# A change to a kernel

A Trainium2 kernel in raw Bass. Each change is traced through the code before it is run; then its result is given, and at the end why.

## The inputs

From the reference program:

~~~python
D_MODEL = 1024
BATCH = 1
SEQ = 256
DEPTH = 4
N_MIXERS = 3
N_MLA = (DEPTH + 2) // 3
N_MOBA = (DEPTH + 1) // 3
N_SSD = DEPTH // 3
NORM_EPS = 1e-6
NEG_INF = -1e30
MAX_POS_OFFSET = 4096
MLA_HEADS = 16
MLA_Q_RANK = 256
MLA_KV_RANK = 256
MLA_NOPE = 128
MLA_ROPE = 64
MLA_V = 128
ROPE_BASE = 10000.0
ATTN_QBLOCK = 128
MOBA_HEADS = 8
MOBA_HEAD_DIM = D_MODEL // MOBA_HEADS
MOBA_BLOCK = 256
MOBA_TOPK = 3
MOBA_QCHUNK = 16
REL_BUCKETS = 32
REL_MAX_DIST = 128
SSD_INNER = 2 * D_MODEL
SSD_HEAD_DIM = 64
SSD_HEADS = SSD_INNER // SSD_HEAD_DIM
SSD_GROUPS = 2
SSD_HEADS_PER_GROUP = SSD_HEADS // SSD_GROUPS
SSD_STATE = 128
SSD_CONV = 4
SSD_CONV_DIM = SSD_INNER + 2 * SSD_GROUPS * SSD_STATE
SSD_IN_DIM = SSD_INNER + SSD_CONV_DIM + SSD_HEADS
SSD_CHUNK = 128
MLP_HIDDEN = 4 * D_MODEL
kernel_name = 'hybrid_mla_moba_ssd_trunk'
~~~

The reference program's inputs, by name, type and shape:

~~~text
x: float32 [1, 256, 1024]
positions: int32 [1, 256]
norm_mix: float32 [4, 1024]
norm_mlp: float32 [4, 1024]
norm_final: float32 [1024]
rel_bias: float32 [32, 8]
mla_w_in: float32 [2, 1024, 576]
mla_q_norm: float32 [2, 256]
mla_w_uq: float32 [2, 256, 3072]
mla_kv_norm: float32 [2, 256]
mla_w_ukv: float32 [2, 256, 4096]
mla_w_o: float32 [2, 2048, 1024]
moba_w_qkv: float32 [1, 1024, 3072]
moba_w_o: float32 [1, 1024, 1024]
ssd_w_in: float32 [1, 1024, 4640]
ssd_conv_w: float32 [1, 4, 2560]
ssd_conv_b: float32 [1, 2560]
ssd_dt_bias: float32 [1, 32]
ssd_a_log: float32 [1, 32]
ssd_d: float32 [1, 32]
ssd_norm: float32 [1, 2048]
ssd_w_out: float32 [1, 2048, 1024]
mlp_w1: float32 [4, 1024, 4096]
mlp_w2: float32 [4, 4096, 1024]
~~~

## The kernel

This version passes the check below. Parts that the changes do not touch are left out, as marked.

~~~python
import math
from contextlib import ExitStack
import numpy as np
import concourse.bass as bass
from concourse import mybir
F32 = mybir.dt.float32
F32R = mybir.dt.float32r
I32 = mybir.dt.int32
ALU = mybir.AluOpType
ACT = mybir.ActivationFunctionType
AX = mybir.AxisListType
P = 128
SEQ = 256
T = SEQ // P
DM = 1024
KD = DM // P
# ... lines 17 to 24 left out
AHEAD = 3
MLA_H, NOPE, ROPE, VD, QR, KVR = 16, 128, 64, 128, 256, 256
MLA_GRP = 4
MLA_SCALE = (NOPE + ROPE) ** -0.5
MOBA_H, MOBA_D = 8, 128
MOBA_SCALE = MOBA_D ** -0.5
BUCKETS, MAX_DIST = 32, 128
SSD_IN, SSD_HD, SSD_H, SSD_G, SSD_N, SSD_CONV = 2048, 64, 32, 2, 128, 4
# ... lines 33 to 51 left out
        half = BUCKETS // 2
# ... lines 53 to 58 left out
class Jobs:
    def __init__(self, bank_ready, bank_free):
        self.bank_ready, self.bank_free = bank_ready, bank_free
        self.at = {}
# ... lines 63 to 65 left out
    def add(self, key, bank=None, ready=None, freed=None):
        b = (self.last + 1) % 4 if bank is None else bank
        self.last = b
        if ready is None:
            self.n_ready[b] += 1
            ready = (self.bank_ready[b], self.n_ready[b])
        if freed is None:
            self.n_free[b] += 1
            freed = (self.bank_free[b], self.n_free[b])
        assert key not in self.at, key
        self.at[key] = (b, ready, freed, self.prev_freed[b])
        self.prev_freed[b] = freed
def build(nc, A, out, stages):
    ctx = ExitStack()
    with ctx:
        def sb(name, shape, dt=F32, c=ctx):
            return c.enter_context(nc.sbuf_tensor(name, shape, dt))
        def sem(name):
            return ctx.enter_context(nc.semaphore(name))
# ... lines 85 to 90 left out
        xn = sb("xn", [P, T, DM])
# ... lines 92 to 94 left out
        ident = sb("ident", [P, P])
        mask = sb("mask", [P, 384])
        junk = sb("junk", [P, DM])
# ... lines 98 to 100 left out
        neghalf = sb("neghalf", [P, 4])
        acc = [[ctx.enter_context(nc.psum_tensor(f"acc{t}{h}", [P, 512], F32)) for h in range(2)] for t in range(T)]
        bank = [ctx.enter_context(nc.psum_tensor(f"bank{b}", [P, 512], F32)) for b in range(4)]
        raw_loaded = [sem(f"raw_loaded{s}") for s in range(SLOTS)]
        w_hi_done = [sem(f"w_hi_done{s}") for s in range(SLOTS)]
        w_split = [sem(f"w_split{s}") for s in range(SLOTS)]
        w_used = [sem(f"w_used{s}") for s in range(SLOTS)]
        bank_ready = [sem(f"bank_ready{b}") for b in range(4)]
        bank_free = [sem(f"bank_free{b}") for b in range(4)]
        ident_loaded = sem("ident_loaded")
        mask_loaded = sem("mask_loaded")
        x_loaded = [sem(f"x_loaded{t}") for t in range(T)]
        x_ready = sem("x_ready")
        gain_loaded = sem("gain_loaded")
        ssq_done = sem("ssq_done")
        ms_done = sem("ms_done")
        rstd_done = sem("rstd_done")
        xn_done = sem("xn_done")
        pool_const = sem("pool_const")
        h_hi_done = sem("h_hi_done")
        acc_done = sem("acc_done")
        relu_done = sem("relu_done")
        usq_done = sem("usq_done")
        uhi_done = sem("uhi_done")
        ulo_done = sem("ulo_done")
        out_stored = sem("out_stored")
        dve_seq = sem("dve_seq")
# ... lines 128 to 137 left out
        drow = sb("drow", [ZT, 2])
        drows = sb("drows", [ZT, 2, SSD_HD])
        scol = sb("scol", [P, P + ZT])
# ... lines 141 to 147 stand in the diff
        with ExitStack() as stage:
            relu = sb("relu", [P, 2, 512], F32, stage)
            rsq = sb("rsq", [P, 2, 512], F32, stage)
            uhi = sb("uhi", [P, 2, 2, SEQ], F32R, stage)
# ... lines 152 to 154 left out
        with ExitStack() as stage:
# ... lines 156 to 174 left out
                ang = sb("ang", [P, 4, T, ROPE // 2], F32, mla)
            bias = sb("bias", [P, MOBA_H, 384], F32, stage)
# ... lines 177 to 208 stand in the diff
        mla_sems = {L: {n: sem(f"{n}_{L}") for n in
                        ("c_ssq_done", "c_ms_done", "c_rstd_done", "cn_done", "c_hi_done", "kp_done", "q_roped")}
                    for kind, L, i in stages if kind == "mla"}
        rope_loaded = sem("rope_loaded")
        qkvg_loaded = sem("qkvg_loaded")
        ang_done = sem("ang_done")
        sin_done = sem("sin_done")
        bias_dram = nc.dram_tensor("bias_rows", (MOBA_H, P, 384), F32, kind="Internal").ap()
        rel_loaded = sem("rel_loaded")
        brow_stored = sem("brow_stored")
        bias_loaded = sem("bias_loaded")
        units, first = [], {}
        def unit(key, a, b, *srcs):
            first[key] = len(units)
            units.append((a, b, srcs))
        def rows(w, lo, hi):
            return w[lo:hi, :].rearrange("(k p) n -> p k n", p=P)
        def cols(w, lo, hi):
            return w[:, lo:hi].rearrange("(k p) n -> p k n", p=P)
        def used(key):
            return w_used[first[key] % SLOTS], first[key] // SLOTS + 1
        jobs = Jobs(bank_ready, bank_free)
# ... lines 231 to 243 left out
        def plan_attn(L, heads, piece, w_o):
            for h in range(heads + 1):
# ... lines 246 to 251 left out
                    jobs.add(("O", L, h - 1))
                last = heads // 2 - 1
# ... lines 254 to 260 stand in the diff
                     cols(A["mla_w_uq"][i], MLA_GRP * (NOPE + ROPE) * g, MLA_GRP * (NOPE + ROPE) * (g + 1)))
                jobs.add(("qpe", L, g))
# ... lines 263 to 302 left out
        def plan_ssd(L):
            w = A["ssd_w_in"][0]
# ... lines 305 to 341 stand in the diff
        stage_unit = {}
        for j, (kind, L, i) in enumerate(stages):
# ... lines 344 to 354 left out
        for j, (kind, L, i) in enumerate(stages):
# ... lines 356 to 368 left out
        def open_job(te, key):
            b, _, _, before = jobs.at[key]
            if before:
                te.wait_ge(*before)
            return bank[b]
        def job_ready(eng, key):
            eng.wait_ge(*jobs.at[key][1])
            return bank[jobs.at[key][0]]
        def ready(key):
            return jobs.at[key][1][0]
        def freed(key):
            return jobs.at[key][2][0]
        def job_copied(eng, key):
            eng.wait_ge(*jobs.at[key][2])
        split_to = {"act": 0, "dve": 0}
        def act_splits(act, key, ahead=AHEAD):
            while split_to["act"] < min(first.get(key, key) + ahead + 1, len(units)):
                n = split_to["act"]
                s, k = n % SLOTS, n // SLOTS
                e = units[n][0] * units[n][1]
                act.wait_ge(raw_loaded[s], raw_count[n])
                if k:
                    act.wait_ge(w_used[s], k)
                nc.scalar.activation(whi[:, s, :e], raw[:, s, :e], ACT.Copy).then_inc(w_hi_done[s], 1)
                split_to["act"] += 1
        def dve_splits(dve, key, ahead=AHEAD):
            while split_to["dve"] < min(first.get(key, key) + ahead + 1, len(units)):
                n = split_to["dve"]
                s, k = n % SLOTS, n // SLOTS
                e = units[n][0] * units[n][1]
                dve.wait_ge(w_hi_done[s], k + 1)
                nc.vector.tensor_tensor(wlo[:, s, :e], raw[:, s, :e], whi[:, s, :e].bitcast(F32),
                                        ALU.subtract).then_inc(w_split[s], 1)
                split_to["dve"] += 1
        dve_count = [0]
        def link(dve, ins):
            dve_count[0] += 1
            ins.then_inc(dve_seq, 1)
            dve.wait_ge(dve_seq, dve_count[0])
# ... lines 408 to 413 left out
        def tok(t):
            return slice(t * P, (t + 1) * P)
# ... lines 416 to 510 left out
        def pe_tr(te, j, t, halves=(0, 1)):
# ... lines 512 to 518 left out
        def tile_ready(te, j, t, halves=(0, 1)):
# ... lines 520 to 529 left out
        def pe_channels(te, ps, key, width, parts=None):
# ... lines 531 to 576 left out
        def pe_out(te, key, lhs, first_unit, last_unit, tiles=range(T)):
# ... lines 578 to 584 left out
        def pe_out_last(te, keys, lhs, lhs_ready, j, begun=False):
# ... lines 586 to 628 left out
        acc_rounds, rounds = {}, 0
        for j, (kind, L, i) in enumerate(stages):
# ... lines 631 to 679 left out
        for kind, L, i in stages:
# ... lines 681 to 963 left out
        def dve_mla(dve, j, L, i):
# ... lines 965 to 981 left out
            for t in range(T):
                src = ps[:, t * ROPE:(t + 1) * ROPE].unsqueeze(1)
# ... lines 984 to 1021 left out
        def act_moba_piece(act, L, h):
# ... lines 1023 to 1032 left out
            nc.scalar.activation(kT[:, h % 2, 0, :], ps[:, SEQ:2 * SEQ], ACT.Copy).then_inc(freed(key), 1)
# ... lines 1034 to 1052 left out
        def pe_bias(te):
# ... lines 1054 to 1056 left out
            nc.tensor.matmul(ps[0:MOBA_H, 0:384], relx[:], onehot[:], start=True, stop=True).then_inc(ready("bias"), 1)
        def dve_bias(dve):
            ps = job_ready(dve, "bias")
            nc.vector.tensor_copy(biasrow[:], ps[0:MOBA_H, 0:384]).then_inc(freed("bias"), 1)
        def pool_bias_store(pool):
            job_copied(pool, "bias")
            pool.dma_start(bias_dram, biasrow[:].unsqueeze(1).to_broadcast([MOBA_H, P, 384])).then_inc(brow_stored, 16)
        def pool_bias_load(pool, j):
            pool.wait_ge(brow_stored, 16)
            wait_x(pool, j, T - 1)
            for dst, off, n in ((bias[:, :, P:3 * P], P - 1, 2 * P), (bias[:, :, 0:P], 2 * P - 1, P)):
# ... lines 1068 to 1073 stand in the diff
                pe_channels(te, open_job(te, key), key, units[first[key]][1])
            pe_first_channels(te, j, ["dt", ("cv", 0)])
            te.wait_ge(ssd_loaded, 96)
            te.wait_ge(drows_done, 1)
            ps = open_job(te, "scol")
# ... lines 1079 to 1093 stand in the diff
                    te.wait_ge(silu_done, 2)
                    ps = open_job(te, "cb")
                    for g in range(SSD_G):
                        for c in range(T):
                            i = g * T + c
# ... lines 1099 to 1157 stand in the diff
                    te.wait_ge(glo_done, n + 1)
# ... lines 1159 to 1165 stand in the diff
            v = dtv[0:SSD_H]
            act_splits(act, "dt")
            act.wait_ge(ssd_loaded, 96)
            nc.scalar.activation(headc[:, 2:3], headc[:, 1:2], ACT.Exp).then_inc(da_done, 1)
            act.wait_ge(dt_abs, 1)
            nc.scalar.activation(v[:, EXP, :], v[:, U, :], ACT.Exp, scale=-1.0).then_inc(dt_exp, 1)
            act.wait_ge(dt_u, 1)
            nc.scalar.activation(v[:, LN, :], v[:, U, :], ACT.Ln).then_inc(dt_ln, 1)
            ps = job_ready(act, "scol")
            nc.scalar.activation(scol[:, 0:116], ps[:, 0:116], ACT.Copy)
# ... lines 1176 to 1184 stand in the diff
                s = n % 2
                if n >= 2:
                    act.wait_ge(silu_done, n - 1)
                nc.scalar.activation(cvin[:, s, :, SSD_CONV - 1:], ps[:].rearrange("p (i n) -> p i n", i=2), ACT.Copy)
                for i in range(2):
                    tile = 16 + 2 * n + i if n < 2 else 2 * (n - 2) + i
                    ins = nc.scalar.activation(cacc[:, s, i, :], ps[:, i * SEQ:(i + 1) * SEQ], ACT.Identity,
                                               bias=scol[:, 80 + tile:81 + tile], scale=scol[:, 60 + tile:61 + tile])
# ... lines 1193 to 1220 stand in the diff
                for i in range(2):
# ... lines 1222 to 1256 stand in the diff
            nc.vector.tensor_copy(drows[:], drow[:].unsqueeze(2).to_broadcast([ZT, 2, SSD_HD])).then_inc(drows_done, 1)
            nc.vector.memset(cvin[:, :, :, 0:SSD_CONV - 1], 0.0)
            dve_splits(dve, "dt")
            ps = job_ready(dve, "dt")
            nc.vector.tensor_scalar(v[:, DT, :], ps[0:SSD_H, 0:SEQ], headc[:, 0:1], None, ALU.add).then_inc(freed("dt"), 1)
# ... lines 1262 to 1272 left out
            link(dve, nc.vector.tensor_tensor(v[:, LN, :], v[:, LN, :], v[:, DEC, :], ALU.add))
            link(dve, nc.vector.tensor_tensor(v[:, LN, :], v[:, LN, :], v[:, DD, :], ALU.mult))
            link(dve, nc.vector.tensor_tensor(v[:, LN, :], v[:, LN, :], v[:, EXP, :], ALU.mult))
            nc.vector.scalar_tensor_tensor(out=v[:, DTO, :], in0=v[:, DT, :], scalar=0.0, in1=v[:, LN, :], op0=ALU.max,
                                           op1=ALU.add).then_inc(dt_out, 1)
            dve.wait_ge(dt_out, 1)
            dve.wait_ge(da_done, 1)
            link(dve, nc.vector.tensor_scalar(v[:, DD, :], v[:, DTO, :], headc[:, 2:3], -1.0, ALU.mult, ALU.mult))
            for c in range(T):
                ins = nc.vector.tensor_tensor_scan(v[:, ACS, tok(c)], ones[0:SSD_H, :].to_broadcast([SSD_H, P]), v[:, DD, tok(c)], 0.0, ALU.mult,
                                                   ALU.add)
            ins.then_inc(acs_done, 1)
            def conv(n):
                dve_splits(dve, ("cv", n))
                job_copied(dve, ("cv", n))
                s = n % 2
                for tap in range(SSD_CONV - 2, -1, -1):
                    for i in range(2):
                        tile = 16 + 2 * n + i if n < 2 else 2 * (n - 2) + i
                        ins = nc.vector.scalar_tensor_tensor(out=cacc[:, s, i, :], in0=cvin[:, s, i, tap:tap + SEQ],
                                                             scalar=scol[:, 20 * tap + tile:20 * tap + tile + 1],
                                                             in1=cacc[:, s, i, :], op0=ALU.mult, op1=ALU.add)
# ... lines 1295 to 1328 stand in the diff
                    tile = 2 * n + i
# ... lines 1330 to 1337 stand in the diff
                dve.wait_ge(ghi_done, n + 1)
                for i in range(2):
                    ins = nc.vector.scalar_tensor_tensor(out=glo[:, n % 2, i, :], in0=gy[:, n % 2, i, :],
                                                         scalar=scol[:, 100 + 2 * n + i:101 + 2 * n + i],
                                                         in1=ghi[:, n % 2, i, :].bitcast(F32), op0=ALU.mult,
                                                         op1=ALU.subtract)
                ins.then_inc(glo_done, 1)
            def mean_square(g):
# ... lines 1346 to 1447 stand in the diff
            for t in range(T):
                ins = nc.vector.tensor_scalar(ang[:, 0, t, :], invf[:], pos_f[:, t:t + 1], None, ALU.mult)
            link(dve, ins)
# ... lines 1451 to 1461 left out
        def act_angles(act):
            act.wait_ge(ang_done, 1)
            nc.scalar.activation(csn[:, :, 1, 0, :], ang[:, 2], ACT.Sin, scale=-1.0).then_inc(sin_done, 1)
# ... lines 1465 to 1469 left out
        def _(sp):
            def gains(j):
# ... lines 1472 to 1475 left out
                if j == NN - 1:
                    src = A["norm_final"].unsqueeze(0)
                else:
                    kind, L, _ = stages[j]
                    src = A["norm_mlp" if kind == "mlp" else "norm_mix"][L:L + 1, :]
                sp.dma_start(gbc[:], src.to_broadcast([P, DM])).then_inc(gain_loaded, 16)
            sp.dma_start(x[:, 0, :], A["x"][0, tok(0), :]).then_inc(x_loaded[0], 16)
# ... lines 1483 to 1485 left out
            for n, (a, b, srcs) in enumerate(units):
# ... lines 1487 to 1494 left out
                for i, src in enumerate(srcs):
                    dst = raw[:, s, :a * b].rearrange("p (a b) -> p a b", a=a)[:, :, i * w:(i + 1) * w]
# ... lines 1497 to 1610 left out
~~~

## The check

Each version is built for the chip and then run in the instruction-level simulator with its race detector on. The run must end, and the outputs must be finite and agree with the reference within bounds. A version can fail by a data race, a semaphore race, a deadlock, NaN or inf, wrong values, a read of memory that it has not written, or a refusal by the build. The simulator fills memory that was never written with NaN and refuses most reads of bytes that still belong to an earlier tile.

## Change 1, to the kernel above

~~~diff
--- before.py
+++ after.py
@@ -141,7 +141,7 @@
         upper = sb("upper", [P, P])
         ones = sb("ones", [P, 1])
         headc = sb("headc", [SSD_H, 4])
-        tokv = sb("tokv", [P, 6, SSD_H])
+        tokv = sb("tokv", [P, 5, SSD_H])
         g_ms = sb("g_ms", [P, SSD_G, T])
         g_rstd = sb("g_rstd", [P, SSD_G, T])
         kp = sb("kp", [P, T, 4, ROPE])
@@ -177,32 +177,32 @@
         dtv = xn[:].rearrange("p t (a n) -> p (t a) n", n=SEQ)
         xdt = xn[:, 0, :].rearrange("p (c n) -> p c n", c=T)
         dxdt = xn[:, 1, 0:512]
-        prevT = xn[:, 1, 512:1024]
-        y_sb = junk[:].rearrange("p (c n) -> p c n", c=T)
+        cross = junk[:].rearrange("p (h n) -> p h n", h=8)
         with ExitStack() as stage:
             xsT = sb("xsT", [P, ZT, SEQ], F32, stage)
             BT = sb("BT", [P, SSD_G, SEQ], F32, stage)
             CT = sb("CT", [P, SSD_G, SEQ], F32, stage)
-            Btok = sb("Btok", [P, SSD_G, P], F32, stage)
+            cbx = sb("cbx", [P, SSD_G, P], F32, stage)
             cbm = sb("cbm", [P, SSD_G, T, P], F32, stage)
             dec = sb("dec", [P, 4, 8, P], F32, stage)
             with ExitStack() as conv_stage:
                 cvin = sb("cvin", [P, 2, 2, SEQ + SSD_CONV - 1], F32, conv_stage)
                 cacc = sb("cacc", [P, 2, 2, SEQ], F32, conv_stage)
+            ghi = sb("ghi", [P, 2, 2, SEQ], F32R, stage)
+            glo = sb("glo", [P, 2, 2, SEQ], F32R, stage)
+            gsq = sb("gsq", [P, 512], F32, stage)
+            gss = [xn[:, 1, 512:1024], sb("gss", [P, 512], F32, stage)[:]]
             gy = sb("gy", [P, 2, 2, SEQ], F32, stage)
             sz = sb("sz", [P, 2, 2, SEQ], F32, stage)
-            gsq = sb("gsq", [P, 512], F32, stage)
-            gss = sb("gss", [P, 512], F32, stage)
-            ghi = sb("ghi", [P, 2, 2, SEQ], F32R, stage)
-            glo = sb("glo", [P, 2, 2, SEQ], F32R, stage)
         acs_dram = nc.dram_tensor("acs_rows", (SSD_H, SEQ), F32, kind="Internal").ap()
         if "ssd" in kinds:
             (ssd_loaded, upper_loaded, acs_stored, dt_abs, dt_exp, dt_u, dt_ln, dt_out, da_done, acs_done, dec_io,
-             drows_done, conv_done, silu_done, dec_diff, dec_exp, dec_ready, dx_done, g_done, gsq_done, gadd_done,
-             ghi_done, glo_done, gms_done, grstd_done, ssd_half, tokv_done) = (sem(n) for n in (
+             drows_done, conv_done, silu_done, dec_exp, dec_ready, dx_done, g_done, gsq_done, gadd_done,
+             ghi_done, glo_done, gms_done, grstd_done, ssd_half, tokv_done, cross_loaded, cross_exp,
+             cross_ready) = (sem(n) for n in (
                  "ssd_loaded upper_loaded acs_stored dt_abs dt_exp dt_u dt_ln dt_out da_done acs_done dec_io "
-                 "drows_done conv_done silu_done dec_diff dec_exp dec_ready dx_done g_done gsq_done gadd_done "
-                 "ghi_done glo_done gms_done grstd_done ssd_half tokv_done").split())
+                 "drows_done conv_done silu_done dec_exp dec_ready dx_done g_done gsq_done gadd_done "
+                 "ghi_done glo_done gms_done grstd_done ssd_half tokv_done cross_loaded cross_exp cross_ready").split())
             dec_loaded = [sem(f"dec_loaded{b}") for b in range(4)]
         at_sems = {L: {n: sem(f"{n}_{L}") for n in ("scores_masked", "exp_done", "probs_normed", "o_hi_done")}
                    for kind, L, i in stages if kind in ("mla", "moba")}
@@ -254,7 +254,7 @@
                 for p in [(h - 4) // 2] if 4 <= h < heads and h % 2 == 0 else [last - 1, last] if h == heads else []:
                     unit(("wo", L, p), 2, DM, rows(w_o, 2 * P * p, 2 * P * (p + 1)))
                 step_unit[L, h] = len(units) - 1
-        out_units = {0: [], 1: [0, 1], 2: [2, 3], 3: [], 4: [4, 5, 6, 7]}
+        out_units = {0: [], 1: [0, 1], 2: [2, 3], 3: [4, 5, 6, 7]}
         def plan_mla_piece(L, i, g, q):
             if q == 0:
                 unit(("uq", L, g), 2, MLA_GRP * (NOPE + ROPE),
@@ -305,37 +305,38 @@
             dt_col = SSD_IN + SSD_XBC
             unit("dt", KD, SSD_H, cols(w, dt_col, dt_col + SSD_H))
             jobs.add("dt", ready=used("dt"))
+            def gate_unit(n, bank=None):
+                unit(("z", n), KD, 256, cols(w, 256 * n, 256 * (n + 1)))
+                jobs.add(("z", n), bank, ready=used(("z", n)))
+            def turned_inputs(q):
+                jobs.add(("xT", q, 0), 2)
+                jobs.add(("xT", q, 1), 3)
             for n in range(10):
                 c = SSD_IN + (SSD_IN + 256 * n if n < 2 else 256 * (n - 2))
                 unit(("cv", n), KD, 256, cols(w, c, c + 256))
-                jobs.add(("cv", n), ready=used(("cv", n)))
+                jobs.add(("cv", n), {8: 1, 9: 2}.get(n), ready=used(("cv", n)))
                 if n == 0:
                     jobs.add("scol")
                 if n == 4:
                     jobs.add("tokv")
                     jobs.add("cb")
-                    jobs.add("Btok")
-            for q in range(5):
-                if q < 4:
-                    jobs.add(("xT", q, 0))
-                    jobs.add(("xT", q, 1))
+                    jobs.add("cbx")
+                if n in (5, 7):
+                    gate_unit((n - 5) // 2)
+                if n == 7:
+                    turned_inputs(0)
+            for q in range(4):
                 if q:
-                    jobs.add(("yT", q - 1, 0))
-                    jobs.add(("yT", q - 1, 1))
-                if q < 4:
-                    for u in range(2):
-                        n = 2 * q + u
-                        unit(("z", n), KD, 256, cols(w, 256 * n, 256 * (n + 1)))
-                        jobs.add(("z", n), ready=used(("z", n)))
-                        if u == 0:
-                            jobs.add(("st", q))
-                    jobs.add(("yd", q, 0))
-                    jobs.add(("yo", q))
-                    jobs.add(("yd", q, 1))
-                if q in (2, 4):
-                    jobs.add(("ss", q // 2 - 1))
+                    gate_unit(2 * q, 2)
+                    gate_unit(2 * q + 1, 3)
+                jobs.add(("y", 2 * q), 0)
+                jobs.add(("y", 2 * q + 1), 1)
+                if q < 3:
+                    turned_inputs(q + 1)
                 for n in out_units[q]:
                     unit(("so", L, n), 2, DM, rows(A["ssd_w_out"][0], 256 * n, 256 * (n + 1)))
+                if q >= 2:
+                    jobs.add(("ss", q - 2), 3)
         bias_in_mla = "moba" in kinds and kinds[0] == "mla"
         if "moba" in kinds and not bias_in_mla:
             jobs.add("bias")
@@ -1068,6 +1069,11 @@
                 src = bass.AP(bias_dram.tensor, off, [[383, P], [P * 384, MOBA_H], [1, n]])
                 pool.dma_start(dst, src).then_inc(bias_loaded, 16)
         DT, EXP, U, LN, DD, DEC, DTO, ACS = range(8)
+        so_of = {L: {n: ("so", L, n) for n in range(8)} for kind, L, i in stages if kind == "ssd"}
+        split_early, split_late = {}, {}
+        for so in so_of.values():
+            split_early = {1: so[1], 2: ("z", 5), 3: ("z", 7)}
+            split_late = {1: ("z", 5), 2: so[3], 3: so[5]}
         def pe_ssd(te, j, L):
             def proj(key):
                 wait_unit(te, key)
@@ -1079,15 +1085,47 @@
             nc.tensor.transpose(ps[:, 0:116], crows[0:116, :], ident[0:116, 0:116])
             nc.tensor.transpose(ps[:, P:P + ZT], drows[:].rearrange("p a b -> p (a b)"),
                                 ident[0:ZT, 0:ZT]).then_inc(ready("scol"), 1)
+            def scan(n):
+                q = n // 2
+                ps = open_job(te, ("y", n))
+                for i in range(2):
+                    hh = [4 * (n % 2) + 2 * i + a for a in range(2)]
+                    ch = [slice(h * SSD_HD, (h + 1) * SSD_HD) for h in hh]
+                    dst = [ps[a * SSD_HD:(a + 1) * SSD_HD, i * SEQ:(i + 1) * SEQ] for a in range(2)]
+                    for a in range(2):
+                        nc.tensor.matmul(dst[a][:, tok(0)], xdt[:, 0, ch[a]], dec[:, (2 * q) % 4, hh[a], :],
+                                         start=True, stop=True)
+                    for a in range(2):
+                        nc.tensor.matmul(dst[a][:, tok(1)], xdt[:, 1, ch[a]], dec[:, (2 * q + 1) % 4, hh[a], :],
+                                         start=True, stop=False)
+                    for a in range(2):
+                        mm = nc.tensor.matmul(dst[a][:, tok(1)], dxdt[:, ch[a]], cross[:, hh[a], :],
+                                              start=False, stop=True)
+                mm.then_inc(ready(("y", n)), 1)
+            def turn_inputs(q):
+                te.wait_ge(silu_done, 2 + 2 * q + 2)
+                for c in range(T):
+                    ps = open_job(te, ("xT", q, c))
+                    for i in range(4):
+                        mm = nc.tensor.transpose(ps[:, i * P:(i + 1) * P], xsT[:, 4 * q + i, tok(c)], ident[:])
+                    mm.then_inc(ready(("xT", q, c)), 1)
+            def sums(g):
+                te.wait_ge(gadd_done, 3 * (g + 1))
+                ps = open_job(te, ("ss", g))
+                for t in range(T):
+                    for i in range(2):
+                        mm = nc.tensor.matmul(ps[:, t:t + 1], gss[g][:, i * SEQ + t * P:i * SEQ + (t + 1) * P],
+                                              ones[:, 0:1], start=i == 0, stop=i == 1)
+                mm.then_inc(ready(("ss", g)), 1)
             for n in range(10):
                 if n:
                     proj(("cv", n))
                 if n == 4:
                     te.wait_ge(dt_out, 1)
                     te.wait_ge(acs_done, 1)
-                    te.wait_ge(dec_io, 2)
+                    te.wait_ge(dec_io, 1)
                     ps = open_job(te, "tokv")
-                    for i, (row, c) in enumerate(((DTO, 0), (DTO, 1), (ACS, 0), (ACS, 1), (DEC, 0), (DEC, 1))):
+                    for i, (row, c) in enumerate(((DTO, 0), (DTO, 1), (ACS, 0), (ACS, 1), (DEC, 0))):
                         mm = nc.tensor.transpose(ps[:, i * SSD_H:(i + 1) * SSD_H], dtv[0:SSD_H, row, tok(c)],
                                                  ident[0:SSD_H, 0:SSD_H])
                     mm.then_inc(ready("tokv"), 1)
@@ -1099,59 +1137,28 @@
                             mm = nc.tensor.matmul(ps[:, i * P:(i + 1) * P], BT[:, g, tok(c)], CT[:, g, tok(c)],
                                                   start=True, stop=True)
                     mm.then_inc(ready("cb"), 1)
-                    ps = open_job(te, "Btok")
+                    ps = open_job(te, "cbx")
                     for g in range(SSD_G):
-                        mm = nc.tensor.transpose(ps[:, g * P:(g + 1) * P], BT[:, g, tok(0)], ident[:])
-                    mm.then_inc(ready("Btok"), 1)
-            job_copied(te, "Btok")
-            def ydiag(q, c):
-                te.wait_ge(dec_ready, 2 * q + c + 1)
-                job_copied(te, ("xT", q, c))
-                ps = open_job(te, ("yd", q, c))
-                for hh in range(8):
-                    mm = nc.tensor.matmul(ps[:, hh * SSD_HD:(hh + 1) * SSD_HD], dec[:, (2 * q + c) % 4, hh, :],
-                                          xdt[:, c, hh * SSD_HD:(hh + 1) * SSD_HD], start=True, stop=True)
-                mm.then_inc(ready(("yd", q, c)), 1)
-            def sums(g):
-                te.wait_ge(gadd_done, 4 * (g + 1))
-                ps = open_job(te, ("ss", g))
-                for t in range(T):
-                    for i in range(2):
-                        mm = nc.tensor.matmul(ps[:, t:t + 1], gss[:, i * SEQ + t * P:i * SEQ + (t + 1) * P],
-                                              ones[:, 0:1], start=i == 0, stop=i == 1)
-                mm.then_inc(ready(("ss", g)), 1)
-            for q in range(5):
-                if q < 4:
-                    te.wait_ge(silu_done, 2 + 2 * q + 2)
-                    for c in range(T):
-                        ps = open_job(te, ("xT", q, c))
-                        for i in range(4):
-                            mm = nc.tensor.transpose(ps[:, i * P:(i + 1) * P], xsT[:, 4 * q + i, tok(c)], ident[:])
-                        mm.then_inc(ready(("xT", q, c)), 1)
+                        mm = nc.tensor.matmul(ps[:, g * P:(g + 1) * P], BT[:, g, tok(0)], CT[:, g, tok(1)],
+                                              start=True, stop=True)
+                    mm.then_inc(ready("cbx"), 1)
+                if n in (5, 7):
+                    proj(("z", (n - 5) // 2))
+                if n == 7:
+                    turn_inputs(0)
+            for q in range(4):
                 if q:
-                    job_copied(te, ("yd", q - 1, 0))
-                    job_copied(te, ("yd", q - 1, 1))
-                    for u in range(2):
-                        ps = open_job(te, ("yT", q - 1, u))
-                        for i in range(2):
-                            for c in range(T):
-                                mm = nc.tensor.transpose(ps[:, i * SEQ + c * P:i * SEQ + (c + 1) * P],
-                                                         y_sb[:, c, (2 * u + i) * P:(2 * u + i + 1) * P], ident[:])
-                        mm.then_inc(ready(("yT", q - 1, u)), 1)
-                if q < 4:
                     proj(("z", 2 * q))
-                    te.wait_ge(dx_done, q + 1)
-                    ps = open_job(te, ("st", q))
-                    nc.tensor.matmul(ps[:], Btok[:, q // 2, :], dxdt, start=True, stop=True).then_inc(ready(("st", q)), 1)
                     proj(("z", 2 * q + 1))
-                    job_copied(te, ("st", q))
-                    ydiag(q, 0)
-                    ps = open_job(te, ("yo", q))
-                    nc.tensor.matmul(ps[:], CT[:, q // 2, tok(1)], prevT, start=True,
-                                     stop=True).then_inc(ready(("yo", q)), 1)
-                    ydiag(q, 1)
-                if q == 2:
-                    sums(0)
+                job_copied(te, ("xT", q, 0))
+                job_copied(te, ("xT", q, 1))
+                te.wait_ge(dx_done, q + 1)
+                te.wait_ge(dec_ready, 2 * (q + 1))
+                te.wait_ge(cross_ready, q + 1)
+                scan(2 * q)
+                scan(2 * q + 1)
+                if q < 3:
+                    turn_inputs(q + 1)
                 for n in out_units[q]:
                     if n >= 6:
                         break
@@ -1159,7 +1166,8 @@
                     if n == 4:
                         te.wait_ge(ssd_half, 2 * T)
                     pe_out(te, ("so", L, n), (ghi[:, n % 2], glo[:, n % 2]), n % 4 == 0, n % 4 == 3)
-            sums(1)
+                if q >= 2:
+                    sums(q - 2)
             pe_out_last(te, [("so", L, n) for n in (6, 7)], [(ghi[:, n % 2], glo[:, n % 2]) for n in (6, 7)],
                         [[(glo_done, n + 1)] for n in (6, 7)], j)
         def act_ssd(act, j, L):
@@ -1176,9 +1184,27 @@
             nc.scalar.activation(scol[:, P:P + ZT], ps[:, P:P + ZT], ACT.Copy).then_inc(freed("scol"), 1)
             job_copied(act, "scol")
             dst = [BT, CT] + [xsT[:, 2 * n:2 * n + 2, :] for n in range(ZT // 2)]
+            def decays(q):
+                for c in range(T):
+                    b = (2 * q + c) % 4
+                    act.wait_ge(dec_loaded[b], 16 * (q // 2 + 1))
+                    for hh in range(8):
+                        ins = nc.scalar.activation(dec[:, b, hh, :], dec[:, b, hh, :], ACT.Exp,
+                                                   bias=tokv[:, 2 + c, 8 * q + hh:8 * q + hh + 1])
+                    ins.then_inc(dec_exp, 1)
+            def cross_decay(q):
+                act.wait_ge(cross_loaded, 16 * (q + 1))
+                nc.scalar.activation(cross, cross, ACT.Exp).then_inc(cross_exp, 1)
             def silu(n):
                 act.wait_ge(conv_done, n + 1)
                 nc.scalar.activation(dst[n][:] if n < 2 else dst[n], cacc[:, n % 2], ACT.Silu).then_inc(silu_done, 1)
+            def gate_silu(n):
+                act_splits(act, ("z", n), AHEAD if n < 2 else 0)
+                ps = job_ready(act, ("z", n))
+                if n >= 2:
+                    act.wait_ge(g_done, n - 1)
+                nc.scalar.activation(sz[:, n % 2].rearrange("p a b -> p (a b)"), ps[:],
+                                     ACT.Silu).then_inc(freed(("z", n)), 1)
             for n in range(10):
                 act_splits(act, ("cv", n))
                 ps = job_ready(act, ("cv", n))
@@ -1193,28 +1219,28 @@
                 ins.then_inc(freed(("cv", n)), 1)
                 if n == 1:
                     act.wait_ge(acs_done, 1)
-                    for i in range(2):
-                        ins = nc.scalar.activation(v[:, DEC, tok(i)], v[:, ACS, tok(i)], ACT.Exp,
-                                                   bias=v[:, ACS, P - 1:P] if i == 0 else 0.0,
-                                                   scale=-1.0 if i == 0 else 1.0).then_inc(dec_io, 1)
+                    nc.scalar.activation(v[:, DEC, tok(0)], v[:, ACS, tok(0)], ACT.Exp, bias=v[:, ACS, P - 1:P],
+                                         scale=-1.0).then_inc(dec_io, 1)
                 if n:
                     silu(n - 1)
                 if n == 4:
-                    ps = job_ready(act, "Btok")
-                    nc.scalar.activation(Btok[:].rearrange("p a b -> p (a b)"), ps[:, 0:SSD_G * P],
-                                         ACT.Copy).then_inc(freed("Btok"), 1)
+                    ps = job_ready(act, "cbx")
+                    nc.scalar.activation(cbx[:].rearrange("p a b -> p (a b)"), ps[:, 0:SSD_G * P],
+                                         ACT.Copy).then_inc(freed("cbx"), 1)
+                if n in (5, 7):
+                    gate_silu((n - 5) // 2)
+                if n == 5:
+                    job_copied(act, "tokv")
+                    decays(0)
+                    cross_decay(0)
             silu(9)
             act.wait_ge(silu_done, 10)
-            def decays(q):
-                for c in range(T):
-                    b = (2 * q + c) % 4
-                    act.wait_ge(dec_diff, 2 * q + c + 1)
-                    nc.scalar.activation(dec[:, b], dec[:, b], ACT.Exp).then_inc(dec_exp, 1)
             def gate_square(n):
                 act.wait_ge(g_done, n + 1)
-                if n:
-                    act.wait_ge(gadd_done, n)
-                nc.scalar.activation(gsq[:], gy[:, n % 2].rearrange("p a b -> p (a b)"), ACT.Square).then_inc(gsq_done, 1)
+                if n % 4 > 1:
+                    act.wait_ge(gadd_done, n - 1 - n // 4)
+                nc.scalar.activation(gsq[:] if n % 4 else gss[n // 4], gy[:, n % 2].rearrange("p a b -> p (a b)"),
+                                     ACT.Square).then_inc(gsq_done, 1)
             def gate_hi(n):
                 if n >= 2:
                     act.wait_ge(*used(("so", L, n - 2)))
@@ -1222,35 +1248,19 @@
                     ins = nc.scalar.activation(ghi[:, n % 2, i, :], gy[:, n % 2, i, :], ACT.Copy,
                                                scale=scol[:, 100 + 2 * n + i:101 + 2 * n + i])
                 ins.then_inc(ghi_done, 1)
-            decays(0)
-            for q in range(5):
-                if 0 < q < 4:
-                    for n in (2 * q - 2, 2 * q - 1):
-                        gate_square(n)
-                        gate_hi(n)
-                if q == 4:
-                    gate_square(6)
-                    gate_square(7)
-                    act_splits(act, ("so", L, 4))
-                    gate_hi(6)
-                    gate_hi(7)
+            for q in range(1, 5):
+                for n in (2 * q - 2, 2 * q - 1):
+                    gate_square(n)
+                    gate_hi(n)
                 if q < 4:
-                    for u in range(2):
-                        n = 2 * q + u
-                        act_splits(act, ("z", n), AHEAD - 1)
-                        ps = job_ready(act, ("z", n))
-                        nc.scalar.activation(sz[:, n % 2].rearrange("p a b -> p (a b)"), ps[:],
-                                             ACT.Silu).then_inc(freed(("z", n)), 1)
-                        if u == 0:
-                            ps = job_ready(act, ("st", q))
-                            nc.scalar.activation(prevT, ps[:], ACT.Copy).then_inc(freed(("st", q)), 1)
-                    ps = job_ready(act, ("yd", q, 0))
-                    nc.scalar.activation(y_sb[:, 0, :], ps[:], ACT.Copy).then_inc(freed(("yd", q, 0)), 1)
-                    act_splits(act, ("z", 2 * q + 1))
-                if q < 3:
-                    decays(q + 1)
-                for n in out_units[q]:
-                    act_splits(act, ("so", L, n), AHEAD - 1)
+                    cross_decay(q)
+                    if q < 3:
+                        decays(q + 1)
+                    act_splits(act, split_early[q], 0)
+                    gate_silu(2 * q)
+                    gate_silu(2 * q + 1)
+                    act_splits(act, split_late[q], 0)
+            act_splits(act, ("so", L, 7), AHEAD - 1)
         def dve_ssd(dve, j, L):
             v = dtv[0:SSD_H]
             dve.wait_ge(ssd_loaded, 96)
@@ -1295,34 +1305,64 @@
                     if tap:
                         link(dve, ins)
                 ins.then_inc(conv_done, 1)
-            def diffs(q):
-                for c in range(T):
-                    b = (2 * q + c) % 4
-                    dve.wait_ge(dec_loaded[b], 16 * (q // 2 + 1))
-                    for hh in range(8):
-                        ins = nc.vector.tensor_scalar(dec[:, b, hh, :], dec[:, b, hh, :],
-                                                      tokv[:, 2 + c, 8 * q + hh:8 * q + hh + 1], 0.0, ALU.subtract,
-                                                      ALU.min)
-                    ins.then_inc(dec_diff, 1)
             def decay_cb(q, c):
                 b = (2 * q + c) % 4
                 dve.wait_ge(dec_exp, 2 * q + c + 1)
-                nc.vector.tensor_tensor(dec[:, b], dec[:, b], cbm[:, q // 2, c, :].unsqueeze(1).to_broadcast([P, 8, P]),
-                                        ALU.mult).then_inc(dec_ready, 1)
+                nc.vector.scalar_tensor_tensor(out=dec[:, b], in0=dec[:, b], scalar=1.0,
+                                               in1=cbm[:, q // 2, c, :].unsqueeze(1).to_broadcast([P, 8, P]),
+                                               op0=ALU.min, op1=ALU.mult).then_inc(dec_ready, 1)
+            def cross_cb(q):
+                dve.wait_ge(cross_exp, q + 1)
+                nc.vector.tensor_tensor(cross, cross, cbx[:, q // 2, :].unsqueeze(1).to_broadcast([P, 8, P]),
+                                        ALU.mult).then_inc(cross_ready, 1)
+            def scaled_inputs(q):
+                hs = slice(8 * q, 8 * q + 8)
+                if q:
+                    dve.wait_ge(*jobs.at["y", 2 * q - 1][1])
+                for c in range(T):
+                    ps = job_ready(dve, ("xT", q, c))
+                    nc.vector.tensor_tensor(xdt[:, c, :].rearrange("p (h d) -> p h d", h=8),
+                                            ps[:].rearrange("p (h d) -> p h d", h=8),
+                                            tokv[:, c, hs].unsqueeze(2).to_broadcast([P, 8, SSD_HD]),
+                                            ALU.mult).then_inc(freed(("xT", q, c)), 1)
+                job_copied(dve, ("xT", q, 0))
+                nc.vector.tensor_tensor(dxdt.rearrange("p (h d) -> p h d", h=8),
+                                        xdt[:, 0, :].rearrange("p (h d) -> p h d", h=8),
+                                        tokv[:, 4, hs].unsqueeze(2).to_broadcast([P, 8, SSD_HD]),
+                                        ALU.mult).then_inc(dx_done, 1)
+            def gate_sum(n):
+                g = n // 4
+                if n % 4 == 0:
+                    return
+                dve.wait_ge(gsq_done, n + 1)
+                if n % 4 > 1:
+                    dve.wait_ge(gadd_done, n - 1 - g)
+                nc.vector.tensor_tensor(gss[g], gss[g], gsq[:], ALU.add).then_inc(gadd_done, 1)
             for n in range(10):
                 conv(n)
                 if n == 4:
                     ps = job_ready(dve, "tokv")
-                    nc.vector.tensor_copy(tokv[:].rearrange("p a b -> p (a b)"),
-                                          ps[:, 0:6 * SSD_H]).then_inc(freed("tokv"), 1)
+                    nc.vector.tensor_copy(tokv[:].rearrange("p a b -> p (a b)")[:, 0:2 * SSD_H], ps[:, 0:2 * SSD_H])
+                    nc.vector.tensor_copy(tokv[:, 4, :], ps[:, 4 * SSD_H:5 * SSD_H])
+                    nc.vector.tensor_scalar(tokv[:].rearrange("p a b -> p (a b)")[:, 2 * SSD_H:4 * SSD_H],
+                                            ps[:, 2 * SSD_H:4 * SSD_H], -1.0, None, ALU.mult).then_inc(freed("tokv"), 1)
                     job_copied(dve, "tokv")
                     dve.wait_ge(upper_loaded, 16)
                     ps = job_ready(dve, "cb")
                     nc.vector.tensor_tensor(cbm[:].rearrange("p g c l -> p (g c) l"), ps[:].rearrange("p (a l) -> p a l", a=4),
                                             upper[:].unsqueeze(1).to_broadcast([P, 4, P]), ALU.mult).then_inc(freed("cb"), 1)
-            job_copied(dve, "cb")
+                if n in (5, 7):
+                    dve_splits(dve, ("z", (n - 5) // 2))
+                if n == 7:
+                    job_copied(dve, "cb")
+                    job_copied(dve, "cbx")
+                    decay_cb(0, 0)
+                    decay_cb(0, 1)
+                    cross_cb(0)
+                if n == 8:
+                    scaled_inputs(0)
             def gate(n):
-                ps = job_ready(dve, ("yT", n // 2, n % 2))
+                ps = job_ready(dve, ("y", n))
                 if n >= 2:
                     dve.wait_ge(glo_done, n - 1)
                 for i in range(2):
@@ -1330,8 +1370,8 @@
                     ins = nc.vector.scalar_tensor_tensor(out=gy[:, n % 2, i, :], in0=xsT[:, tile, :],
                                                          scalar=scol[:, P + tile:P + tile + 1],
                                                          in1=ps[:, i * SEQ:(i + 1) * SEQ], op0=ALU.mult, op1=ALU.add)
-                ins.then_inc(freed(("yT", n // 2, n % 2)), 1)
-                job_copied(dve, ("yT", n // 2, n % 2))
+                ins.then_inc(freed(("y", n)), 1)
+                job_copied(dve, ("y", n))
                 job_copied(dve, ("z", n))
                 nc.vector.tensor_tensor(gy[:, n % 2], gy[:, n % 2], sz[:, n % 2], ALU.mult).then_inc(g_done, 1)
             def gate_lo(n):
@@ -1346,102 +1386,67 @@
                 ps = job_ready(dve, ("ss", g))
                 nc.vector.tensor_scalar(g_ms[:, g, :], ps[:, 0:T], SSD_G / SSD_IN, EPS, ALU.mult,
                                         ALU.add).then_inc(freed(("ss", g)), 1)
-            for q in range(5):
+            def half_residual():
+                dve.wait_ge(grstd_done, 1)
+                for t in range(T):
+                    if t == 0:
+                        dve.wait_ge(acc_done, acc_rounds[j])
+                    else:
+                        dve.wait_ge(*used(("so", L, 3)))
+                    for half in range(2):
+                        c = slice(512 * half, 512 * half + 512)
+                        nc.vector.scalar_tensor_tensor(out=x[:, t, c], in0=acc[t][half][:],
+                                                       scalar=g_rstd[:, 0, t:t + 1], in1=x[:, t, c], op0=ALU.mult,
+                                                       op1=ALU.add).then_inc(ssd_half, 1)
+            for q in range(1, 5):
                 if q < 4:
-                    hs = slice(8 * q, 8 * q + 8)
-                    if q:
-                        dve.wait_ge(dx_done, q)
-                    for c in range(T):
-                        ps = job_ready(dve, ("xT", q, c))
-                        nc.vector.tensor_tensor(xdt[:, c, :].rearrange("p (h d) -> p h d", h=8),
-                                                ps[:].rearrange("p (h d) -> p h d", h=8),
-                                                tokv[:, c, hs].unsqueeze(2).to_broadcast([P, 8, SSD_HD]),
-                                                ALU.mult).then_inc(freed(("xT", q, c)), 1)
-                if q:
-                    gate(2 * q - 2)
-                    gate(2 * q - 1)
+                    scaled_inputs(q)
+                for n in (2 * q - 2, 2 * q - 1):
+                    gate(n)
+                for n in (2 * q - 2, 2 * q - 1):
+                    gate_sum(n)
+                    gate_lo(n)
                 if q < 4:
-                    job_copied(dve, ("xT", q, 0))
-                    nc.vector.tensor_tensor(dxdt.rearrange("p (h d) -> p h d", h=8),
-                                            xdt[:, 0, :].rearrange("p (h d) -> p h d", h=8),
-                                            tokv[:, 4, hs].unsqueeze(2).to_broadcast([P, 8, SSD_HD]),
-                                            ALU.mult).then_inc(dx_done, 1)
-                if q == 0:
-                    diffs(0)
-                    decay_cb(0, 0)
-                    decay_cb(0, 1)
-                if q == 4:
-                    dve_splits(dve, ("so", L, 4))
-                if q:
-                    gate_lo(2 * q - 2)
-                    gate_lo(2 * q - 1)
-                if q == 3:
-                    dve.wait_ge(grstd_done, 1)
-                    for t in range(T):
-                        if t == 0:
-                            dve.wait_ge(acc_done, acc_rounds[j])
-                        else:
-                            dve.wait_ge(*used(("so", L, 3)))
-                        for half in range(2):
-                            c = slice(512 * half, 512 * half + 512)
-                            nc.vector.scalar_tensor_tensor(out=x[:, t, c], in0=acc[t][half][:],
-                                                           scalar=g_rstd[:, 0, t:t + 1], in1=x[:, t, c], op0=ALU.mult,
-                                                           op1=ALU.add).then_inc(ssd_half, 1)
-                if q < 4:
-                    dve_splits(dve, ("z", 2 * q), AHEAD - 1)
-                    dve_splits(dve, ("z", 2 * q + 1), AHEAD - 1)
-                    if q < 3:
-                        diffs(q + 1)
-                    ps = job_ready(dve, ("yo", q))
-                    nc.vector.tensor_tensor(y_sb[:, 1, :].rearrange("p (h d) -> p h d", h=8),
-                                            ps[:].rearrange("p (h d) -> p h d", h=8),
-                                            tokv[:, 5, hs].unsqueeze(2).to_broadcast([P, 8, SSD_HD]),
-                                            ALU.mult).then_inc(freed(("yo", q)), 1)
-                    job_copied(dve, ("yo", q))
-                    ps = job_ready(dve, ("yd", q, 1))
-                    nc.vector.tensor_tensor(y_sb[:, 1, :], ps[:], y_sb[:, 1, :], ALU.add).then_inc(freed(("yd", q, 1)), 1)
+                    cross_cb(q)
                     if q < 3:
                         decay_cb(q + 1, 0)
                         decay_cb(q + 1, 1)
-                    dve_splits(dve, ("z", 2 * q + 1))
-                if q == 2:
-                    mean_square(0)
-                if q == 4:
-                    mean_square(1)
-                for n in out_units[q]:
-                    dve_splits(dve, ("so", L, n), AHEAD - 1)
-                if q == 4:
-                    dve.wait_ge(grstd_done, 2)
+                    dve_splits(dve, split_early[q], 0)
+                    if q == 3:
+                        mean_square(0)
+                        half_residual()
+                    dve_splits(dve, split_late[q], 0)
+            dve_splits(dve, ("so", L, 7), 0)
+            mean_square(1)
+            dve_splits(dve, ("so", L, 7), AHEAD - 1)
+            dve.wait_ge(grstd_done, 2)
             dve.wait_ge(ssd_half, 2 * T)
         def pool_ssd(pool, j, L):
             def load(q):
                 for c in range(T):
                     b = (2 * q + c) % 4
                     if q >= 2:
-                        pool.wait_ge(*jobs.at["yd", q - 2, c][1])
+                        pool.wait_ge(*jobs.at["y", 2 * q - 3][1])
                     src = acs_dram[8 * q:8 * q + 8, tok(c)].unsqueeze(0).to_broadcast([P, 8, P])
                     pool.dma_start(dec[:, b], src).then_inc(dec_loaded[b], 16)
+            def load_cross(q):
+                if q:
+                    pool.wait_ge(*jobs.at["y", 2 * q - 1][1])
+                src = acs_dram[8 * q:8 * q + 8, tok(1)].unsqueeze(0).to_broadcast([P, 8, P])
+                pool.dma_start(cross, src).then_inc(cross_loaded, 16)
             pool.wait_ge(acs_done, 1)
             pool.dma_start(acs_dram, dtv[0:SSD_H, ACS, :]).then_inc(acs_stored, 16)
             pool.wait_ge(acs_stored, 16)
             load(0)
+            load_cross(0)
             load(1)
-            for n in range(8):
-                g = n // 4
-                pool.wait_ge(gsq_done, n + 1)
-                if n % 4:
-                    pool.wait_ge(gadd_done, n)
-                    nc.gpsimd.tensor_tensor(gss[:], gss[:], gsq[:], ALU.add).then_inc(gadd_done, 1)
-                else:
-                    if g:
-                        pool.wait_ge(*jobs.at["ss", 0][1])
-                    nc.gpsimd.tensor_copy(gss[:], gsq[:]).then_inc(gadd_done, 1)
-                if n in (1, 3):
-                    load(n // 2 + 2)
-                if n == 7 or n == 3:
-                    pool.wait_ge(*jobs.at["ss", g][2])
-                    pool.wait_ge(gadd_done, n + 1)
-                    nc.gpsimd.tensor_tensor(g_rstd[:, g, :], g_ms[:, g, :], neghalf[:, 0:T], ALU.pow).then_inc(grstd_done, 1)
+            for q in range(1, 4):
+                load_cross(q)
+                if q < 3:
+                    load(q + 1)
+            for g in range(SSD_G):
+                pool.wait_ge(*jobs.at["ss", g][2])
+                nc.gpsimd.tensor_tensor(g_rstd[:, g, :], g_ms[:, g, :], neghalf[:, 0:T], ALU.pow).then_inc(grstd_done, 1)
         def dve_angles(dve):
             dve.wait_ge(rope_loaded, 32)
             link(dve, nc.vector.tensor_copy(pos_f[:], pos_i[:]))
~~~

### Trace

1. Hunks in order.
- Buffers: `tokv` shrinks from 6 to 5 rows. `cross` takes over `junk`, `cbx` replaces `Btok`, and `gss` becomes `xn[:, 1, 512:1024]` plus one tile. The stage order becomes `ghi, glo, gsq, gss, gy, sz`. `dec_diff` goes; `cross_loaded`, `cross_exp` and `cross_ready` come.
- Plan: `out_units` has four entries. `z` units 0 and 1 move among the `cv` units. `("y", n)` sits on banks 0 and 1, `xT` and the later `z` on banks 2 and 3, `ss` on bank 3.
- PE: `scan`, `turn_inputs`, `sums`; `dec_io` threshold 1; five `tokv` transposes; `cbx` matmuls.
- ACT: `decays` with a bias, `cross_decay`, `gate_silu`, and a loop `range(1, 5)`.
- DVE: `decay_cb` with a min, `cross_cb`, `scaled_inputs`, `gate_sum`, `half_residual`, and a loop `range(1, 5)`.
- Pool: `load`, `load_cross`, and two `pow` instructions; its `gss` adds are removed.

2. Stage space. Before, `gy, sz, gsq, gss, ghi, glo` took 4096+4096+2048+2048+4096+4096 bytes, and the new order holds the same six sizes. `tokv` is smaller. `cbx` has the size of `Btok`. No growth.

3. Overlay with the conv buffers. `cvin` is 2·2·259·4 = 4144 bytes and `cacc` 4096, so 8240 together. `ghi` and `glo` cover 0..8192, `gsq` 8192..10240, the second `gss` 10240..12288, `gy` 12288..16384, `sz` from 16384. `gate_silu(0)` writes `sz` during the conv loop, outside the first 8240 bytes. `gsq` overlaps the end of `cacc`, whose last reader is `silu(9)` on ACT, and ACT is also the writer in `gate_square(1)`; ACT additionally waits for `silu_done` 10 in between. Closed.

4. `gss[0]` over `dtv`. `xn[:, 1, 512:1024]` is rows DTO and ACS. Its first write is `gate_square(0)`, after `g_done` 1, which follows the scan. The scan follows the `tokv` copy, and the `acs_dram` store was awaited with `acs_stored` 16. Those readers are done.

5. `scan` accumulation, n=0, i=0. The order is: tok(0) for a=0 and a=1 with start, tok(1) for a=0 and a=1 with start, then `cross` for both with `start=False`. The Trainium skill's PSUM page says a first matmul clears the written bits of the whole bank over the quadrants it writes, and leaves the data. a=0 writes quadrants 0 and 1, a=1 quadrants 2 and 3. In each pair the last start is the tok(1) matmul, so its bits are set when `cross` adds. The i=1 starts clear bits after the i=0 sums are complete. Closed. Heads `4*(n%2)+2*i+a` match tile 2n+i in `gate`.

6. Banks in the prologue. `xT(0,0)` takes bank 2 and `("cv", 9)` takes bank 2 after it. PE at `cv9` waits for the `xT(0,0)` free, which DVE gives in `scaled_inputs(0)` at n=8, after `conv(8)`. `cv8` is on bank 1 and is opened before that. `turn_inputs(0)` needs `silu_done` 4, and `silu(3)` runs on ACT at n=4. No cycle.

7. `gsq` reuse. `gadd_done` goes n=1→1, 2→2, 3→3, 5→4, 6→5, 7→6. `gate_square(2)` waits for 2-1-0 = 1 and `gate_square(6)` for 6-1-1 = 4. `gate_square(5)` has no such wait, but needs `g_done` 6, from a DVE instruction after `gate_sum(3)`, and DVE is strict FIFO. `sums(0)` asks for 3 and `sums(1)` for 6: matched.

8. `decay_cb` overflow. The exponent acs[l]-acs[s] is no longer clipped before `ACT.Exp`, so it is positive below the diagonal and may overflow to inf. `op0=ALU.min` with 1.0 turns inf into 1 before the product with the zero of `cbm`. Whether inf occurs depends on data not printed. It does not reach an output through this path.

9. The decays, counted. Which q are exponentiated? ACT calls `decays(0)` at n=5, then in `for q in range(1, 5)` runs `if q < 3: decays(q + 1)`, so q=1 gives `decays(2)` and q=2 gives `decays(3)`. Is there a `decays(1)`? The old loop began at q=0, so its `decays(q + 1)` reached 1. The new text after `silu(9)` holds only `act.wait_ge(silu_done, 10)` and the definitions. The diff and the printed lines between its hunks cover this part of `act_ssd` without a gap, and no call with 1 stands there.

10. The same on DVE. `decay_cb(0, 0)` and `decay_cb(0, 1)` stand at n=7; the loop from q=1 calls `decay_cb(q + 1, …)` for 2 and 3. `decay_cb(1, …)` is absent too. The only left-out lines in `dve_ssd` belong to the `dt` preparation, before the closures are defined.

11. Run to the block.
- After the prologue `dec_exp` is 2 and `dec_ready` is 2. PE q=0 waits `dec_ready` 2, passes, runs `scan(0)`, `scan(1)` and `turn_inputs(1)`.
- Pool passes `load_cross(1)` and `load(2)` on y1.
- DVE q=1: `scaled_inputs(1)`, `gate(0)`, `gate(1)`, `gate_sum`, `gate_lo`, `cross_cb(1)` (`cross_exp` 2 comes from ACT q=1). Then `decay_cb(2, 0)` waits `dec_exp` 2·2+0+1 = 5.
- ACT q=1: `cross_decay(1)` and `decays(2)` bring `dec_exp` to 4. The next increments come from `decays(3)` at q=2, after `gate_square(2)`, which waits `g_done` 3.
- `g_done` 3 comes from DVE `gate(2)`, in DVE q=2, behind the blocked `decay_cb(2, 0)`.
- PE q=1 waits `dec_ready` 4, while only DVE's blocked `decay_cb` could move it from 2. `gate(2)` would also need `y2`, which PE issues after that wait.

The cycle holds on every schedule: DVE waits for ACT, ACT for DVE, and PE for DVE.

12. Remaining places. `load_cross(2)` on Pool waits y3, which is never made, a consequence of the same stop. Weight splits ahead of q=1 depend on `SLOTS`, which is left out, but a block there would also be a hang. `gate_silu(2)` waits `g_done` 1 and covers the reuse of `sz`.

13. Weighing. The overflow in step 8 is possible and is absorbed by the min. The missing quarter q=1 in steps 9 to 11 is certain: `dec_exp` stops at 4 while DVE asks for 5, and `dec_ready` stops at 2 while PE asks for 4. The forecast is a deadlock in the second quarter of the SSD mixer.

Verdict before the run: it deadlocks (chance of passing: 3 in 100).

### Result

The version produced NaN or inf.

~~~text
NonfiniteError: dt.float32@dec_set:[[4096, 128], [1, 128]]_acted has 130 nonfinite elements, 0.79345703125%
~~~

## Trying a fix

The message names the tensor `dec`: partition step 4096 = 4·8·128, 128 columns, so one head's `nc.scalar.activation(dec[:, b, hh, :], …, ACT.Exp, bias=tokv…)` in `decays`. 130 of 16384 outputs, 0.79345703125%, are nonfinite. Rows of `acs` decrease, so below the diagonal acs[l]-acs[s] is positive and the unclipped `Exp` overflows. The change removed the `ALU.min` of `diffs`; step 8 saw the overflow, but `decay_cb`'s min comes after the refused write. A repair must bound the exponent before `Exp`. Relu(acs[s]-acs[l]) followed by `Exp` with scale -1.0 does so within `decays`, adding no DVE work; it needs unnegated `tokv`. Steps 9 to 11 also hold: quarter 1 lacks `decays(1)` and both `decay_cb` calls, which would deadlock next.

~~~diff
--- before.py
+++ after.py
@@ -1190,7 +1190,9 @@
                     act.wait_ge(dec_loaded[b], 16 * (q // 2 + 1))
                     for hh in range(8):
-                        ins = nc.scalar.activation(dec[:, b, hh, :], dec[:, b, hh, :], ACT.Exp,
-                                                   bias=tokv[:, 2 + c, 8 * q + hh:8 * q + hh + 1])
+                        ins = nc.scalar.activation(dec[:, b, hh, :], dec[:, b, hh, :], ACT.Relu,
+                                                   bias=tokv[:, 2 + c, 8 * q + hh:8 * q + hh + 1], scale=-1.0)
                     ins.then_inc(dec_exp, 1)
+                    act.wait_ge(dec_exp, 2 * (2 * q + c) + 1)
+                    nc.scalar.activation(dec[:, b], dec[:, b], ACT.Exp, scale=-1.0).then_inc(dec_exp, 1)
             def cross_decay(q):
                 act.wait_ge(cross_loaded, 16 * (q + 1))
@@ -1236,4 +1238,5 @@
             silu(9)
             act.wait_ge(silu_done, 10)
+            decays(1)
             def gate_square(n):
                 act.wait_ge(g_done, n + 1)
@@ -1308,5 +1311,5 @@
             def decay_cb(q, c):
                 b = (2 * q + c) % 4
-                dve.wait_ge(dec_exp, 2 * q + c + 1)
+                dve.wait_ge(dec_exp, 2 * (2 * q + c + 1))
                 nc.vector.scalar_tensor_tensor(out=dec[:, b], in0=dec[:, b], scalar=1.0,
                                                in1=cbm[:, q // 2, c, :].unsqueeze(1).to_broadcast([P, 8, P]),
@@ -1343,8 +1346,6 @@
                 if n == 4:
                     ps = job_ready(dve, "tokv")
-                    nc.vector.tensor_copy(tokv[:].rearrange("p a b -> p (a b)")[:, 0:2 * SSD_H], ps[:, 0:2 * SSD_H])
-                    nc.vector.tensor_copy(tokv[:, 4, :], ps[:, 4 * SSD_H:5 * SSD_H])
-                    nc.vector.tensor_scalar(tokv[:].rearrange("p a b -> p (a b)")[:, 2 * SSD_H:4 * SSD_H],
-                                            ps[:, 2 * SSD_H:4 * SSD_H], -1.0, None, ALU.mult).then_inc(freed("tokv"), 1)
+                    nc.vector.tensor_copy(tokv[:].rearrange("p a b -> p (a b)"),
+                                          ps[:, 0:5 * SSD_H]).then_inc(freed("tokv"), 1)
                     job_copied(dve, "tokv")
                     dve.wait_ge(upper_loaded, 16)
@@ -1399,4 +1400,6 @@
                                                        scalar=g_rstd[:, 0, t:t + 1], in1=x[:, t, c], op0=ALU.mult,
                                                        op1=ALU.add).then_inc(ssd_half, 1)
+            decay_cb(1, 0)
+            decay_cb(1, 1)
             for q in range(1, 5):
                 if q < 4:
~~~

The exponent is now at most zero, so `Exp` stays finite. Each chunk raises `dec_exp` twice: ACT waits for the odd count before `Exp`, DVE for the even one. Both calls for quarter 1 stand after the ten convolutions, so `dec_ready` reaches 4 before PE needs it. No buffer or semaphore is added. The risks are weight-slot waits, which rest on the omitted `SLOTS`, and a hidden race in quarters that have not yet run; a pass is somewhat likelier than not. Chance of passing: 72 in 100.

The patched version passed the check.

The pass confirms finite activations and a run past quarter 1; the patched version was not run on a chip. No hunk was tested alone, so the deadlock repair rests on the code. The patch cures both faults. It gives up the subtraction fused into `Exp` and the negated `tokv` rows, and adds a Relu pass and an ACT wait per chunk. `op0=ALU.min` in `decay_cb` is kept and no longer guards against overflow.

## Why change 1 failed

The rule comes from the message: an activation's own result must be finite, even if later code would hide it. Earlier, `diffs` subtracted and took `ALU.min` with 0.0 before Exp.

The second rule: each quarter that PE waits for through `dec_ready` needs its own `decays` and `decay_cb` calls.

On a chip, min would turn inf into 1 and the zero of `upper` would erase it, by the code's arithmetic (not run). For the overflow only the checker objects.

The trace in hindsight. Step 8 went wrong. It found the overflow, then closed it with "It does not reach an output through this path", assuming that only outputs are tested. The removed clip before Exp and the new `ALU.min` with 1.0 after it suggested that exponents above 0 were possible, though the input magnitudes are not printed.

Step 13 then ranked by certainty and missed the time: `decays(0)` runs at n == 5, long before the quarter where the cycle could close.

The deadlock of steps 9 to 11 stands by the code but was not run, since the simulator stopped first. The patched version lacks it: it adds `decays(1)` before the ACT loop, and `decay_cb(1, 0)` and `decay_cb(1, 1)` before the DVE loop.

To carry over. When a change moves a clip from before an exponential to after it, bound the exponent over the masked entries too, because this check refuses a nonfinite result of the activation itself.
